# A change to a kernel

A Trainium2 kernel in Tile. Each change is traced through the code before it is run; then its result is given, and at the end why.

## The inputs

From the reference program:

~~~python
D_MODEL = 1024
BATCH = 1
SEQ = 1024
DEPTH = 1
HEAD_DIM = D_MODEL // 16
CONV_HEADS = 6
POOL_GROUPS = 4
SGU_HEADS = 6
CONV_W = CONV_HEADS * HEAD_DIM
POOL_W = POOL_GROUPS * HEAD_DIM
SGU_W = SGU_HEADS * HEAD_DIM
D_MIX = CONV_W + POOL_W + SGU_W
D_IN = 3 * CONV_W + POOL_W + 2 * SGU_W
CONV_K = 3
POOL_WINDOWS = (2, 4, 8, 16)
CHUNK = 128
N_EXPERTS = 32
N_GROUPS = 4
EXPERTS_PER_GROUP = N_EXPERTS // N_GROUPS
TOP_K = 2
D_FF = D_MODEL // 2
ROW_BLOCK = 128
ADA_CHUNKS = 6
DEEPNORM_ALPHA = (2 * DEPTH) ** 0.25
DEEPNORM_BETA = (8 * DEPTH) ** -0.25
LN_EPS = 1e-5
kernel_name = "hybrid_conv_pool_sgu_grouped_moe_deepnorm"
_drawn_inputs = setup_inputs
def setup_inputs(seed: int = 0) -> dict:
    key = jax.random.key(seed)
    ks = jax.random.split(key, 24)
    f32 = jnp.float32
    nrm = lambda k, shape, sc: jax.random.normal(k, shape, f32) * sc
    L, D = DEPTH, D_MODEL
    return {
        "x": nrm(ks[0], (BATCH, SEQ, D), 1.0),
        "c": nrm(ks[1], (BATCH, D), 1.0),
        "w_ada": nrm(ks[2], (L, D, ADA_CHUNKS * D), 0.5 * D ** -0.5),
        "b_ada": nrm(ks[3], (L, ADA_CHUNKS * D), 0.01),
        "w_in": nrm(ks[4], (L, D, D_IN), D ** -0.5),
        "conv_w": nrm(ks[5], (L, CONV_K, CONV_W), CONV_K ** -0.5),
        "conv_b": nrm(ks[6], (L, CONV_W), 0.01),
        "pool_w": nrm(ks[7], (L, POOL_GROUPS, HEAD_DIM, HEAD_DIM), HEAD_DIM ** -0.5),
        "pool_scale": 1.0 + nrm(ks[8], (L, POOL_W), 0.1),
        "sgu_ln_g": 1.0 + nrm(ks[9], (L, SGU_W), 0.01),
        "sgu_ln_b": nrm(ks[10], (L, SGU_W), 0.01),
        "sgu_w": nrm(ks[11], (L, SGU_HEADS, CHUNK, CHUNK), CHUNK ** -0.5),
        "sgu_b": 1.0 + nrm(ks[12], (L, SGU_HEADS, CHUNK), 0.01),
        "w_out": nrm(ks[13], (L, D_MIX, D), DEEPNORM_BETA * D_MIX ** -0.5),
        "ln1_g": 1.0 + nrm(ks[14], (L, D), 0.01),
        "ln1_b": nrm(ks[15], (L, D), 0.01),
        "w_router": nrm(ks[16], (D, N_EXPERTS), D ** -0.5),
        "b_router": nrm(ks[17], (N_EXPERTS,), 0.01),
        "w_gate": nrm(ks[18], (L, N_EXPERTS, D, D_FF), D ** -0.5),
        "w_up": nrm(ks[19], (L, N_EXPERTS, D, D_FF), D ** -0.5),
        "w_down": nrm(ks[20], (L, N_EXPERTS, D_FF, D), DEEPNORM_BETA * D_FF ** -0.5),
        "ln2_g": 1.0 + nrm(ks[21], (L, D), 0.01),
        "ln2_b": nrm(ks[22], (L, D), 0.01),
    }
def setup_inputs(seed=0):
    import zlib
    import numpy as np
    out = dict(_drawn_inputs(seed))
    spreads = {}
    factors = {'b_ada': 3.76,
     'conv_b': 23.793,
     'pool_scale': 6.601,
     'sgu_ln_g': 23.529,
     'sgu_ln_b': 37.513,
     'sgu_b': 25.058,
     'ln1_g': 4.267,
     'ln1_b': 4.443,
     'b_router': 5.821,
     'ln2_g': 170.983,
     'ln2_b': 172.814}
    for name, (base, spread) in spreads.items():
        noise = np.random.default_rng([zlib.crc32(name.encode()), seed]).standard_normal(out[name].shape)
        drawn = base * np.exp(spread * noise) if base else spread * noise
        out[name] = __import__('jax').numpy.asarray(drawn.astype(out[name].dtype))
    for name, factor in factors.items():
        out[name] = (out[name] * factor).astype(out[name].dtype)
    return out
~~~

## The kernel

This version passes the check below. Parts that the changes do not touch are left out, as marked.

~~~python
from contextlib import ExitStack
import concourse.bass as bass
import concourse.tile as tile
from concourse import mybir
from concourse._compat import with_exitstack
F32 = mybir.dt.float32
F32R = mybir.dt.float32r
BF = mybir.dt.bfloat16
I32 = mybir.dt.int32
U32 = mybir.dt.uint32
AF = mybir.ActivationFunctionType
OP = mybir.AluOpType
AX = mybir.AxisListType
PSUM = bass.MemoryType.PSUM
DRAM = bass.MemoryType.DRAM
P = 128
D = 1024
S = 1024
NT = S // P
KD = D // P
HD = 64
CW = 6 * HD
PW = 4 * HD
SW = 6 * HD
WINS = (2, 4, 8, 16)
NE = 32
NG = 4
EPG = NE // NG
FF = 512
KF = FF // P
ALPHA = 2.0 ** 0.25
EPS = 1e-5
NOTOK = 1 << 16
NOID = 2048
NR = 18
AHEAD, FADE = 9, 12
@with_exitstack
def hybrid_trunk(ctx: ExitStack, tc: tile.TileContext, x, c, w_ada, b_ada, w_in, conv_w, conv_b,
# ... lines 39 to 46 left out
    const = ctx.enter_context(tc.tile_pool(name="const", bufs=1))
    rp = ctx.enter_context(tc.tile_pool(name="rp", bufs=NR))
    qp = ctx.enter_context(tc.tile_pool(name="qp", bufs=12))
    sm = ctx.enter_context(tc.tile_pool(name="sm", bufs=2))
    zps = ctx.enter_context(tc.tile_pool(name="zps", bufs=3, space=PSUM))
    tps = ctx.enter_context(tc.tile_pool(name="tps", bufs=2, space=PSUM))
    dram = ctx.enter_context(tc.tile_pool(name="dram", bufs=1, space=DRAM))
    ctx.enter_context(tc.manual_schedule())
    def rt(shape, name, dt=F32):
        return rp.tile(shape, dt, tag="r", name=name)
    def qt(shape, name, dt=F32):
        return qp.tile(shape, dt, tag="q", name=name)
    def small(shape, name, dt=F32, bufs=2):
        return sm.tile(shape, dt, name=name, tag=name, bufs=bufs)
    def zp(name):
        return zps.tile([P, 2, 512], F32, tag="z", name=name)
    def tp(name):
        return tps.tile([P, 512], F32, tag="t", name=name)
    def flat(ps):
        return ps.rearrange("p a b -> p (a b)")
    def by_row(v, k):
        return v.rearrange("q (p k) -> q k p", k=k)
    def bcast(v, n):
        return bass.AP(tensor=v.tensor, offset=v.offset, ap=[[0, P], [1, n]])
# ... lines 71 to 73 left out
    def load_rows():
        for r0, v in ((0, b_ada[0:2 * D].rearrange("(b p) -> b p", p=P)), (16, conv_w.rearrange("j (b p) -> (j b) p", p=P)),
                      (25, conv_b.rearrange("(b p) -> b p", p=P)), (28, pool_scale.rearrange("(b p) -> b p", p=P)),
                      (30, sgu_ln_g[0].rearrange("(b p) -> b p", p=P)), (33, sgu_ln_b[0].rearrange("(b p) -> b p", p=P))):
            nc.scalar.dma_start(rows[r0:r0 + v.shape[0]], v)
# ... lines 79 to 81 left out
    ident = const.tile([P, P], F32, name="ident")
    nc.vector.tensor_scalar(ident, jp, 0.0, None, op0=OP.is_equal)
    upper = const.tile([P, P], BF, name="upper")
    nc.vector.tensor_scalar(upper, jp, 0.0, None, op0=OP.is_ge)
    before = const.tile([P, P], BF, name="before")
    nc.vector.tensor_scalar(before, jp, 0.0, None, op0=OP.is_gt)
    ones = const.tile([P, P], F32, name="ones")
    nc.vector.memset(ones, 1.0)
    ones_b = const.tile([P, P], BF, name="ones_b")
    nc.vector.memset(ones_b, 1.0)
    tid = const.tile([P, NT], I32, name="tid")
    nc.gpsimd.iota(tid, pattern=[[P, NT]], base=0, channel_multiplier=1)
    eid = const.tile([P, NE], F32, name="eid")
    nc.gpsimd.iota(eid, pattern=[[1, NE]], base=0, channel_multiplier=0,
                   allow_small_or_imprecise_dtypes=True)
    gkey = const.tile([P, NG], F32, name="gkey")
    nc.gpsimd.iota(gkey, pattern=[[-1, NG]], base=NG, channel_multiplier=0,
                   allow_small_or_imprecise_dtypes=True)
    rcnt = const.tile([P, 2, 16], F32, name="rcnt")
# ... lines 101 to 107 left out
    warm = const.tile([1, 1], F32, name="warm")
    eps = const.tile([P, 1], F32, name="eps")
# ... lines 110 to 112 left out
    cact = const.tile([P, KD], F32, name="cact")
    nc.scalar.activation(cact, ct_ps[:, :KD], AF.Silu)
    par = const.tile([P, 36], F32, name="par")
    def turn_rows():
        ps = tp("pt_ps")
        nc.tensor.transpose(ps[:, :36], rows, ident[:36, :36])
        nc.vector.tensor_copy(par, ps[:, :36])
        nc.vector.tensor_scalar(par[:, KD:2 * KD], par[:, KD:2 * KD], 1.0, None, op0=OP.add)
    pw = const.tile([P, 2, P], F32, name="pw")
    nc.gpsimd.memset(pw, 0.0)
    wr = const.tile([P, KD, NE], F32, name="wr")
    br = const.tile([P, NE], F32, name="br")
# ... lines 125 to 139 left out
    def turn_ws(sw_raw, g):
        ps = tp("ws_ps")
        for j in range(3):
            nc.tensor.transpose(ps[:, j * P:(j + 1) * P], sw_raw[:, 3 * g + j], ident)
        nc.vector.tensor_mul(wst[:, 3 * g:3 * g + 3], ps[:, :3 * P].rearrange("p (h t) -> p h t", t=P),
                             upper[:, None, :].to_broadcast([P, 3, P]))
    def gate_bias():
        ps = tp("gb_ps")
        for hd in range(6):
            h0 = HD * (hd % 2)
            nc.tensor.matmul(ps[h0:h0 + HD, hd // 2 * P:(hd // 2 + 1) * P], ones[:, 0:HD], wst[:, hd], start=True, stop=True)
        for j in range(3):
            nc.vector.scalar_tensor_tensor(bs[:, j], ps[:, j * P:(j + 1) * P], par[:, 33 + j:34 + j], bs[:, j],
                                           op0=OP.mult, op1=OP.add)
    table = dram.tile([(S + P) * NE, 2], I32, name="table")
    hrow = dram.tile([S, D], F32, name="hrow")
    acc_d = dram.tile([S, D], F32, name="acc_d")
    def clear_table():
        fill = qt([P, (S + P) * NE // P, 2], "fill", I32)
        nc.gpsimd.memset(fill[:, :, 0], NOTOK)
        nc.gpsimd.memset(fill[:, :, 1], 0)
        nc.gpsimd.dma_start(table.rearrange("(p j) w -> p (j w)", p=P), fill.rearrange("p j w -> p (j w)"))
    QC = D // 4
    cond = const.tile([P, 2, KD], F32, name="cond")
    xq, wq, ada_w = [], [], []
    def load_ada(g):
        for i in range(2):
            w = rt([P, 2, 4, QC], "ada_w")
            for h in range(2):
                c0 = h * D + g * QC
                nc.sync.dma_start(w[:, h], w_ada[4 * i * P:(4 * i + 4) * P, c0:c0 + QC].rearrange(
                    "(k p) c -> p k c", p=P))
            ada_w.append(w)
    def load_xq(g, half):
        if half == 0:
            xq.append(rt([P, 2, 4, QC], "x_q"))
        nc.sync.dma_start(xq[g][:, half], x[half * 512:half * 512 + 512, g * QC:(g + 1) * QC].rearrange(
            "(a p) c -> p a c", p=P))
    def load_wq(g):
        w = qt([P, 2, 3 * P], "w_q")
        nc.sync.dma_start(w, w_in[g * QC:(g + 1) * QC, V0:V0 + SW].rearrange("(k p) n -> p k n", p=P))
        wq.append(w)
    def make_cond(g):
        acc = qt([P, 2, QC], "acc0")
        for k in range(KD):
            w = ada_w[2 * g + k // 4][:, :, k % 4]
            if k == 0:
                nc.vector.tensor_scalar(acc, w, cact[:, 0:1], None, op0=OP.mult)
            else:
                nc.vector.scalar_tensor_tensor(acc, w, cact[:, k:k + 1], acc, op0=OP.mult, op1=OP.add)
            yield
# ... lines 191 to 206 left out
    def load_in(i):
        w = qt([P, KD, P], "w_in")
        c0 = order[i][2]
        nc.sync.dma_start(w, w_in[:, c0:c0 + P].rearrange("(k p) n -> p k n", p=P))
        return w
    def split_in(w):
        wh = qt([P, KD, P], "w_hi", F32R)
        nc.scalar.activation(wh, w, AF.Copy)
        wl = qt([P, KD, P], "w_lo", F32R)
        nc.vector.tensor_sub(wl, w, wh.bitcast(F32))
        return wh, wl
# ... lines 218 to 221 left out
    def load_quarter(g):
        load_ada(g)
        load_wq(g)
        load_xq(g, 0)
        load_xq(g, 1)
# ... lines 227 to 233 left out
    def make_h(half, k):
        ps = tp("xt_ps")
        for j in range(4):
            nc.tensor.transpose(ps[:, j * P:(j + 1) * P], xq[k // 2][:, half, j, k % 2 * P:(k % 2 + 1) * P], ident)
        hf = qt([P, 512], "hf")
        nc.scalar.activation(hf, ps, AF.Identity, scale=cond[:, 1, k:k + 1], bias=cond[:, 0, k:k + 1])
        o = (slice(None), k % 2, slice(half * 512, half * 512 + 512))
        nc.scalar.activation(hh[k // 2][o], hf, AF.Copy)
        nc.vector.tensor_sub(hl[k // 2][o], hf, hh[k // 2][o].bitcast(F32))
    def z_part(wh, wl, ps, k, h):
        rhh = hh[k // 2][:, k % 2, h * 512:(h + 1) * 512]
        rhl = hl[k // 2][:, k % 2, h * 512:(h + 1) * 512]
        nc.tensor.matmul(ps[:, h], wh, rhh, start=k == 0, stop=False)
        nc.tensor.matmul(ps[:, h], wh, rhl, start=False, stop=False)
        nc.tensor.matmul(ps[:, h], wl, rhh, start=False, stop=k == KD - 1)
    y = []
    def put_y(b, write):
        if not y:
            y.extend(rt([P, KD, 2 * P], f"y{i}") for i in range(4))
        for i in range(4):
            write(y[i][:, b], slice(2 * i * P, (2 * i + 2) * P))
    gc_sb, gb_sb, pool_in, mixed = {}, {}, {}, {}
    def conv(b, ps):
        pr = qt([P, S], "prod")
        nc.vector.tensor_mul(pr, ps, gc_sb[b])
        acc = qt([P, S], "conv")
        nc.scalar.activation(acc, pr, AF.Identity, scale=par[:, 22 + b:23 + b], bias=par[:, 25 + b:26 + b])
        for lag in (1, 2):
            q = 22 + b - 3 * lag
            nc.vector.scalar_tensor_tensor(acc[:, lag:], pr[:, :S - lag], par[:, q:q + 1], acc[:, lag:],
                                           op0=OP.mult, op1=OP.add)
        put_y(b, lambda o, sl: nc.vector.tensor_mul(o, acc[:, sl], gb_sb[b][:, sl]))
# ... lines 266 to 283 left out
    def pool_mix(b):
        ps = zp("pm_ps")
        for h in range(2):
            nc.tensor.matmul(ps[:, h], pw[:, b], pool_in[b][:, h * 512:(h + 1) * 512], start=True, stop=True)
        put_y(3 + b, lambda o, sl: nc.scalar.activation(o, flat(ps)[:, sl], AF.Copy, scale=par[:, 28 + b:29 + b]))
    vt, vn = {}, []
    v_mv = const.tile([P, NT, 2], F32, name="v_mv")
    def v_turn(t):
        ps = tp("v_ps")[:, :SW]
        for b in range(3):
            nc.tensor.transpose(ps[:, b * P:(b + 1) * P], vt[b][:, t * P:(t + 1) * P], ident)
        if t % 4 == 0:
            vn.append(rt([P, 4, SW], f"vn{t // 4}"))
        st = small([P, 6], "v_st")
        nc.vector.bn_stats(st, ps)
        nc.vector.bn_aggr(v_mv[:, t], st)
        nc.scalar.activation(vn[t // 4][:, t % 4], ps, AF.Copy)
    def v_norm(g):
        r = v_mv[:, 4 * g:4 * g + 4, 1]
        nc.scalar.activation(r, r, AF.Sqrt, bias=eps)
        nc.vector.reciprocal(r, r)
        for j in range(4):
            o, mv = vn[g][:, j], v_mv[:, 4 * g + j]
            nc.vector.tensor_scalar(o, o, mv[:, 0:1], mv[:, 1:2], op0=OP.subtract, op1=OP.mult)
    def sgu_mix(j):
        ps = zp("mix_ps")
        for n in range(NT):
            for h in range(2):
                hd = 2 * j + h
                nc.tensor.matmul(ps[h * HD:(h + 1) * HD, n // 4, (n % 4) * P:(n % 4 + 1) * P],
                                 vn[n // 4][:, n % 4, hd * HD:(hd + 1) * HD], wst[:, hd], start=True, stop=True)
        mixed[j] = qt([P, S], "mix")
        nc.vector.scalar_tensor_tensor(
            mixed[j].rearrange("p (n t) -> p n t", t=P), flat(ps).rearrange("p (n t) -> p n t", t=P),
            par[:, 30 + j:31 + j], bs[:, j:j + 1, :].to_broadcast([P, NT, P]), op0=OP.mult, op1=OP.add)
    g2row = const.tile([P, D], F32, name="g2row")
    later = {}
    def ada_rows(acc, i):
        ps = zp("ada_ps")
        for h in range(2):
            nc.tensor.matmul(ps[:, h], ones, acc[:, i * D + h * 512:i * D + (h + 1) * 512], start=True, stop=True)
        return flat(ps)
    def rest_of_ada():
        w = {}
        def load(i):
            if i < 2 * KD:
                j, k = 1 + i // KD, i % KD
                w[i] = rt([P, 2 * D], "ada_w")
                nc.sync.dma_start(w[i], w_ada[k * P:(k + 1) * P, j * 2 * D:(j + 1) * 2 * D])
        def begin(j):
            later[j] = rt([P, 2 * D], "ada_acc")
            nc.gpsimd.memset(later[j], 0.0)
            nc.gpsimd.dma_start(later[j][0:1], b_ada[None, j * 2 * D:(j + 1) * 2 * D])
# ... lines 337 to 348 left out
    def rows_first():
        later["g1"] = qt([P, D], "g1row")
        nc.scalar.activation(later["g1"], ada_rows(later[1], 0), AF.Copy)
        later["sh2"] = qt([P, D], "sh2")
        nc.scalar.activation(later["sh2"], ada_rows(later[1], 1), AF.Copy)
    def load_ln1():
        ln1 = later["ln1"] = rt([P, 2, D], "ln1")
        nc.gpsimd.dma_start(ln1[:, 0], bcast(ln1_g[0], D))
        nc.gpsimd.dma_start(ln1[:, 1], bcast(ln1_b[0], D))
    def rows_second():
        ln1 = later["ln1"]
        mod = later["mod"] = rt([P, 2, D], "mod")
        ps = ada_rows(later[2], 0)
        for h in range(2):
            nc.vector.scalar_tensor_tensor(mod[:, h], ps, 1.0, ln1[:, h], op0=OP.add, op1=OP.mult)
        nc.vector.tensor_add(mod[:, 1], mod[:, 1], later["sh2"])
        nc.scalar.activation(g2row, ada_rows(later[2], 1), AF.Copy)
        nc.scalar.activation(ln1, ln1, AF.Copy, scale=ALPHA)
    def finish(i, ps):
        kind, b, _ = order[i]
        if kind in ("gc", "gb", "v"):
            t = qt([P, S], kind)
            nc.scalar.activation(t, flat(ps), AF.Copy)
            {"gc": gc_sb, "gb": gb_sb, "v": vt}[kind][b] = t
        elif kind == "xc":
            conv(b, flat(ps))
        elif kind == "p":
            pool(b, flat(ps))
        else:
            put_y(5 + b, lambda o, sl: nc.vector.tensor_mul(o, flat(ps)[:, sl], mixed[b][:, sl]))
    ysp = {}
    def split_y(t, k0=0, k1=KD):
        if k0 == 0:
            ysp[t] = qt([P, KD, P], "y_hi", F32R), qt([P, KD, P], "y_lo", F32R)
        hi, lo = (v[:, k0:k1] for v in ysp[t])
        v = y[t // 2][:, k0:k1, t % 2 * P:(t % 2 + 1) * P]
        nc.scalar.activation(hi, v, AF.Copy)
        nc.vector.tensor_sub(lo, v, hi.bitcast(F32))
    woh, wol, wo_raw = [], [], []
    def load_wo(i):
        h, k = divmod(i, 4)
        w = qt([P, 2, 512], "wo_raw")
        nc.sync.dma_start(w, w_out[2 * k * P:(2 * k + 2) * P, h * 512:(h + 1) * 512].rearrange("(k p) n -> p k n", p=P))
        nc.vector.tensor_mul(w, w, later["g1"][:, None, h * 512:(h + 1) * 512].to_broadcast([P, 2, 512]))
        wo_raw.append(w)
    def split_wo(i):
        if i % 2 == 0:
            woh.append(rt([P, 4, 512], "woh", F32R))
            wol.append(rt([P, 4, 512], "wol", F32R))
        sl = slice(i % 2 * 2, i % 2 * 2 + 2)
        nc.scalar.activation(woh[-1][:, sl], wo_raw[i], AF.Copy)
        nc.vector.tensor_sub(wol[-1][:, sl], wo_raw[i], woh[-1][:, sl].bitcast(F32))
    zs3 = [zp("z_ps") for _ in range(3)]
    steps = [(h, k) for g in range(4) for h in range(2) for k in (2 * g, 2 * g + 1)]
    wq_split = {}
    def split_wq(g):
        hi, lo = qt([P, 2, 3 * P], "wq_hi", F32R), qt([P, 2, 3 * P], "wq_lo", F32R)
        nc.scalar.activation(hi, wq[g], AF.Copy)
        nc.vector.tensor_sub(lo, wq[g], hi.bitcast(F32))
        wq_split[g] = hi, lo
    def first_blocks(s):
        h, k = steps[s]
        hi, lo = wq_split[k // 2]
        for i in range(3):
            z_part(hi[:, k % 2, i * P:(i + 1) * P], lo[:, k % 2, i * P:(i + 1) * P], zs3[i], k, h)
    ada_steps = rest_of_ada()
    for _ in make_cond(0):
        pass
    load_quarter(3)
    split_wq(0)
    ahead = make_cond(1)
    for s in range(16):
        g, j = divmod(s, 4)
        make_h(*steps[s])
        for _ in range(2):
            next(ahead, None)
        if s:
            first_blocks(s - 1)
        if j == 2:
            for _ in ahead:
                pass
            if g < 3:
                split_wq(g + 1)
            if g < 2:
                ahead = make_cond(g + 2)
    raw[3] = load_in(3)
    raw[4] = load_in(4)
    first_blocks(15)
    sw_raw = load_params()
    next(ada_steps)
    split[3] = split_in(raw.pop(3))
    for i in range(3):
        finish(i, zs3[i])
    split[4] = split_in(raw.pop(4))
    raw[5] = load_in(5)
    clear_table()
    between = {(3, k): [lambda t=k: v_turn(t)] for k in range(KD)}
    between[4, 1] = [lambda: turn_ws(sw_raw, 0)]
    between[4, 4] = [lambda: turn_ws(sw_raw, 1)]
    between[5, 1] = [gate_bias]
    for b in range(2):
        between[nb - 3 + b, 3] = [lambda b=b: pool_mix(b)]
    between[nb - 2, 5] = [rows_second]
    for k in range(6):
        between.setdefault((nb - 1, k | 1), []).append(lambda k=k: split_wo(k))
    between[nb - 1, 5].append(lambda: split_y(0, 0, KD - 1))
    rows_due = None
    for i in range(3, nb):
        kind, b, _ = order[i]
        if i + 3 < nb:
            raw[i + 3] = load_in(i + 3)
        if i >= nb - 2:
            for k in range(4):
                load_wo(4 * (i - nb + 2) + k)
        if i == nb - 4:
            load_ln1()
        if kind == "u":
            sgu_mix(b)
        ps = zp("z_ps")
        for k in range(KD):
            for h in range(2):
                z_part(split[i][0][:, k], split[i][1][:, k], ps, k, h)
            for f in between.get((i, k), ()):
                f()
        del split[i]
        finish(i, ps)
        if i + 2 < nb:
            split[i + 2] = split_in(raw.pop(i + 2))
        if i in (3, 4):
            v_norm(i - 3)
        if rows_due == i:
            rows_first()
        for _ in range(2):
            if rows_due is None or i > rows_due:
                if next(ada_steps, None) == "rows":
                    rows_due = i + 1
                    break
    split_y(0, KD - 1, KD)
    for k in range(6, KD):
        split_wo(k)
    xres = {}
    def load_x(i):
        xres[i] = rt([P, 2, D], "x_res")
        nc.sync.dma_start(xres[i], x[2 * i * P:(2 * i + 2) * P].rearrange("(a p) d -> p a d", p=P))
    FIXED, BIG, DOUBLE, HALF = 4, 16, 4, P // 2
    PAIRS = (NE - BIG) // 2
    items = [(n,) for n in range(FIXED)]
    rest = [n for n in range(FIXED, BIG) if n != DOUBLE]
    rest.insert(1, DOUBLE)
    pairs = [(BIG + 2 * j, BIG + 2 * j + 1) for j in range(PAIRS)]
    for kind in "PBPBB" * 3 + "BPBBP":
        items.append((rest.pop(0),) if kind == "B" else pairs.pop(0))
    perm = const.tile([P, NE], I32, name="perm")
    place_of = {}
    def expert(n):
        if n not in place_of:
            place_of[n] = bass.ds(nc.sync.value_load(perm[0:1, n:n + 1], min_val=0, max_val=NE - 1), 1)
        return place_of[n]
    chunks, part_of = [], []
    for m in range(len(items) + 1):
        steps_ = [(w, h, m) for h in range(2) for w in (w_gate, w_up)] if m < len(items) else []
        at_ = 2 if m == 1 else len(steps_)
        steps_[at_:at_] = [(w_down, h, m - 1) for h in range(2)] if m else []
        for w, h, i in steps_:
            part = 1 + part_of[-1] if part_of else 0
            chunks += [(w, n, h) for n in items[i]]
            part_of += [part] * len(items[i])
    WHOLE = {items[0][0]} | set(range(BIG, NE))
    split_needed = [n not in WHOLE for _, n, _ in chunks]
    loaded = []
    over = {}
    def any_chunk(w, h, parts):
        t = parts[0]
        a = w.shape[1] // P // 2
        nc.gpsimd.indirect_dma_start(
            out=t, out_offset=None, in_=w.rearrange("e (p h a) n -> (e p h) (a n)", p=P, h=2, a=a),
            in_offset=bass.IndirectOffsetOnAxis(ap=over["w"][:, h:h + 1], axis=0))
        return split_tile(*parts)
    def load_chunk(queue=nc.sync):
        i = len(loaded)
        if i == len(chunks):
            return
        w, n, h = chunks[i]
        at = w[n:n + 1] if n < FIXED else w[expert(n)]
        t = rt([P, 2048], "w_raw")
        if w is w_down and n == EARLY:
            ld = queue.dma_start(t, at.rearrange("o (b p a) n -> p (o b) (a n)", b=2, p=P)[:, h])
        else:
            ld = queue.dma_start(t, at.rearrange("o (p a) n -> p (o a n)", p=P)[:, h * 2048:(h + 1) * 2048])
        if flow.last is not None:
            tc.add_manual_dep(ld.ins, flow.last.ins.name, mybir.DependencyInfo(
                mybir.DependencyClass.Sync, mybir.DependencyReason.DATA), reason="a short queue of loads")
        loaded.append(t)
        flow.used += 1
    def split_tile(w, wh=None, wl=None, later=False):
        if wh is None:
            wh = rt([P, 2048], "wh", F32R)
        nc.scalar.activation(wh, w, AF.Copy)
        if wl is None:
            wl = rt([P, 2048], "wl", F32R)
        def rest():
            nc.vector.tensor_sub(wl, w, wh.bitcast(F32))
        if later:
            return (wh, wl), rest
        rest()
        return wh, wl
    hrows, hts, bases = {}, {}, {}
    def project(t, ps, steps):
        hi, lo = ysp[t]
        for k, h in steps:
            wh, wl = (w[2 * h + k // 4][:, k % 4] for w in (woh, wol))
            nc.tensor.matmul(ps[:, h], hi[:, k], wh, start=k == 0, stop=False)
            nc.tensor.matmul(ps[:, h], hi[:, k], wl, start=False, stop=False)
            nc.tensor.matmul(ps[:, h], lo[:, k], wh, start=False, stop=k == KD - 1)
    def residual(t, ps):
        z = qt([P, D], "z1")
        st = small([P, 4], "n1_st", bufs=3)
        nm, sd = st[:, 1:2], st[:, 2:3]
        nc.vector.scalar_tensor_tensor(z, xres[t // 2][:, t % 2], ALPHA, flat(ps), op0=OP.mult, op1=OP.add,
                                       accum_out=st[:, 0:1])
        nc.vector.tensor_scalar(nm, st[:, 0:1], -1.0 / D, None, op0=OP.mult)
        h, xn = qt([P, D], "h2"), qt([P, D], "xn")
        nc.scalar.activation(h, z, AF.Square, bias=nm, accum_out=sd)
        nc.scalar.activation(sd, sd, AF.Sqrt, bias=eps, scale=1.0 / D)
        mod = later["mod"]
        nc.vector.scalar_tensor_tensor(xn, z, nm, mod[:, 0], op0=OP.add, op1=OP.mult)
        nc.vector.reciprocal(sd, sd)
        nc.vector.scalar_tensor_tensor(h, xn, sd, mod[:, 1], op0=OP.mult, op1=OP.add)
        hrows[t] = h
        nc.gpsimd.dma_start(hrow[t * P:(t + 1) * P], h)
        bases[t] = z, st
    def load_table(func):
        nc.scalar.activation(warm, eps[0:1], func)
    def store_base(t):
        (z, st), ln1 = bases.pop(t), later["ln1"]
        nc.vector.scalar_tensor_tensor(z, z, st[:, 1:2], ln1[:, 0], op0=OP.add, op1=OP.mult)
        nc.vector.scalar_tensor_tensor(z, z, st[:, 2:3], ln1[:, 1], op0=OP.mult, op1=OP.add)
        nc.gpsimd.dma_start(acc_d[t * P:(t + 1) * P], z)
    seen = const.tile([P, NE], BF, name="seen")
    nc.gpsimd.memset(seen, 0.0)
    spacer = const.tile([1, 1], F32, name="spacer")
    picks, places, logits, scatters = {}, {}, {}, []
    ids = const.tile([P, NE], I32, name="ids")
    ids_f = const.tile([P, NE], F32, name="ids_f")
    tabf = const.tile([P, NE], F32, name="tabf")
    nc.gpsimd.memset(tabf, float(NOID))
    slot = const.tile([P, P], BF, name="slot")
    nc.gpsimd.iota(slot, pattern=[[1, P]], base=0, channel_multiplier=0, allow_small_or_imprecise_dtypes=True)
    tpart = const.tile([P, NT, 2], F32, name="tpart")
# ... lines 598 to 601 left out
    GROUPS = [(0, 1, 2), (3, 4), (5, 6, 7)]
    GT = max(map(len, GROUPS))
    GROUP_OF = {t: g for g in GROUPS for t in g}
    def route_turn(t):
        h = hrows.pop(t)
        ht = qt([P, KD, P], "h2t")
        for g in range(2):
            ps = tp("h2t_ps")
            for j in range(4):
                nc.tensor.transpose(ps[:, j * P:(j + 1) * P], by_row(h, KD)[:, 4 * g + j], ident)
            nc.scalar.activation(ht[:, 4 * g:4 * g + 4], ps.rearrange("p (a b) -> p a b", b=P), AF.Copy)
        hts[t] = ht
    stack = const.tile([P, NE], F32, name="stack")
    nc.vector.tensor_reduce(stack, ident.rearrange("p (a e) -> p e a", e=NE), axis=AX.X, op=OP.add)
    lgt = {}
    def route_logits(t):
        ht = hts.pop(t)
        ps = tp("lt_ps")[:, :P]
        n = P // NE
        for k in range(KD):
            q = slice(k % n * NE, (k % n + 1) * NE)
            nc.tensor.matmul(ps[q], wr[:, k], ht[:, k], start=k < n, stop=k >= KD - n)
        lgt[t] = small([P, P], "lgt")
        nc.scalar.activation(lgt[t], ps, AF.Copy)
    def route_sum(t):
        ps = tp("lg_ps")[:, :NE]
        nc.tensor.matmul(ps, lgt.pop(t), stack, start=True, stop=True)
        g = GROUP_OF[t]
        if t == g[0]:
            logits[g] = small([P, GT, NE], "lg", bufs=1)
        nc.vector.tensor_add(logits[g][:, t - g[0]], ps, br)
# ... lines 633 to 639 left out
        def wide(v, k):
            return v.to_broadcast([P, n, k])
# ... lines 642 to 687 left out
    def route_place(g):
# ... lines 689 to 691 left out
        for j in range(n):
            earlier = [mask[:, i] for i in range(j)] + ([seen] if g[0] else [])
            nc.tensor.matmul(ps[:, j], before, mask[:, j], start=True, stop=not earlier)
            for i, e in enumerate(earlier):
# ... lines 696 to 706 left out
    def route_list(g):
        n = len(g)
        at, who = places[g][2:]
        ps = tp("tab_ps")[:, :NE]
        for i in range(4 * n):
            nc.tensor.matmul(ps, at[:, i // 2], who[:, i // 4, i // 2 % 2, i % 2], start=i == 0, stop=i == 4 * n - 1)
        if g[-1] < NT - 1:
            nc.vector.tensor_add(tabf, tabf, ps)
        else:
            nc.vector.tensor_add(ids_f, tabf, ps)
            nc.vector.tensor_copy(ids, ids_f)
    def route_store(g):
        n = len(g)
        di, pay = places.pop(g)[:2]
        for j in range(n):
            for q in range(2):
                nc.gpsimd.memset(spacer, 0.0)
                st = nc.gpsimd.indirect_dma_start(
                    out=table, out_offset=bass.IndirectOffsetOnAxis(ap=di[:, j, q:q + 1], axis=0),
                    in_=pay[:, j, q], in_offset=None)
                for o in scatters:
                    tc.declare_no_dep(st.ins, o.ins, reason="slots of other assignments")
                scatters.append(st)
# ... lines 730 to 732 left out
    def slots_used():
        return flow.used + flow.others
    def take(later=False):
        i = flow.taken
        flow.taken += 1
        if not split_needed[i]:
            return (loaded[i],)
        flow.used += 1
        return split_tile(loaded[i], later=later)
    def fill(reserve, queue=nc.sync):
        while (len(loaded) < len(chunks) and slots_used() + reserve < NR and
               (not flow.gone or len(loaded) - flow.gone < max(AHEAD, NR - len(loaded) // FADE))):
            load_chunk(queue)
    def parts_gone(last, n):
        flow.last = last
        for i in range(flow.gone, flow.gone + n):
            ready.pop(0)
            flow.used -= 1 + split_needed[i]
        flow.gone += n
        now = part_of[flow.gone] if flow.gone < len(chunks) else 0
        while (flow.taken < len(loaded) and part_of[flow.taken] - now < flow.lead and
               (not split_needed[flow.taken] or slots_used() + 1 < NR)):
            ready.append(take())
        fill(2)
    def keep_warm(n):
        ps = zp("warm_ps")
        for _ in range(n):
            nc.tensor.matmul(ps[:, 0], ident, g2row[:, 0:512], start=True, stop=True)
    EARLY = items[0][0]
    SIDES = (slice(0, HALF), slice(HALF, P))
    bound = S - 1
    early = {}
    def gather(idx, dst, rows=S):
        nc.gpsimd.indirect_dma_start(
            out=dst[0:idx.shape[0]], out_offset=None, in_=hrow[0:rows],
            in_offset=bass.IndirectOffsetOnAxis(ap=idx, axis=0), bounds_check=rows - 1, oob_is_err=False)
    def early_gather():
        at = early["ids"] = const.tile([HALF, 1], I32, name="early_ids")
        nc.vector.tensor_copy(at, tabf[0:HALF, EARLY:EARLY + 1])
        x_ = early["x"] = qt([P, D], "x_e")
        nc.scalar.activation(x_[0:HALF], g2row[0:HALF], AF.Copy, scale=0.0)
        gather(at, x_, GROUPS[-1][0] * P)
    def early_pad():
        ps = tp("pad_ps")
        nc.tensor.matmul(ps[:, 0:1], ones_b, seen[:, EARLY:EARLY + 1], start=True, stop=True)
        pad = small([1, 1], "e_pad", bufs=1)
        nc.vector.tensor_scalar(pad, ps[0:1, 0:1], float(HALF), 0.0, op0=OP.subtract, op1=OP.min)
        nc.vector.tensor_sub(seen[0:1, EARLY:EARLY + 1], seen[0:1, EARLY:EARLY + 1], pad)
    def early_turn():
        x_ = early.pop("x")
        xt = early["xt"] = qt([P, KD, HALF], "x_te")
        ps = tp("xe_ps")
        for j in range(KD):
            nc.tensor.transpose(ps[:, j * HALF:(j + 1) * HALF], by_row(x_, KD)[0:HALF, j], ident[0:HALF, 0:HALF])
        nc.scalar.activation(xt.rearrange("p a b -> p (a b)"), ps, AF.Copy)
    def gate_up_half(xt, ps, k, m, w):
        for k in range(k, k + 4):
            for i, sl in enumerate(SIDES):
                c0 = (k % 4) * 512 + i * 2 * P
                last = nc.tensor.matmul(ps[sl, m, 0:2 * P], xt[:, k], w[:, c0:c0 + 2 * P],
                                        start=k == 0, stop=k == KD - 1)
        return last
    def swiglu_half(ps):
        gh = qt([P, 2, 2 * P], "m_ghe")
        nc.scalar.activation(gh[:, 0], ps[:, 0, 0:2 * P], AF.Silu)
        nc.vector.tensor_mul(gh[:, 1], gh[:, 0], ps[:, 1, 0:2 * P])
        return gh[:, 1]
    def turn_half(h):
        ps = tp("mhe_ps")
        for j in range(2):
            nc.tensor.transpose(ps[:, j * P:(j + 1) * P], by_row(h, 2)[:, j], ident)
        ht = qt([P, 2, P], "m_hte")
        nc.scalar.activation(ht.rearrange("p a b -> p (a b)"), ps[:, 0:2 * P], AF.Copy)
        return ht
    def down_half(ht, ps, i, w):
        for a in range(2):
            for j, sl in enumerate(SIDES):
                last = nc.tensor.matmul(ps[sl, 0], ht[:, a, SIDES[i]], w[:, a * D + j * 512:a * D + j * 512 + 512],
                                        start=a + i == 0, stop=a + i == 2)
        return last
    def half_lists(v):
        ps = tp("hl_ps")
        for j in range(2):
            for sl in SIDES:
                nc.tensor.matmul(ps[sl, j:j + 1], ident[:, SIDES[j]], v, start=True, stop=True)
        return ps[:, 0:2]
    AHEAD_SPLIT = 2
    GU_ORDER = ((0, 0), (0, 1), (4, 0), (4, 1))
# ... lines 821 to 891 left out
    left = const.tile([P, 2, NE], F32, name="left")
    trips = const.tile([P, NE], F32, name="trips")
    trip_i = const.tile([P, 1], I32, name="trip_i")
    rowbase = const.tile([P, 3], F32, name="rowbase")
# ... lines 896 to 901 left out
    tie_c = const.tile([P, 1], F32, name="tie_c")
    eid_c = const.tile([P, 1], F32, name="eid_c")
    nc.gpsimd.iota(tie, pattern=[[-1, NE]], base=NE - 1, channel_multiplier=0, allow_small_or_imprecise_dtypes=True)
    nc.gpsimd.memset(tie[:, 0:FIXED], 0.0)
    nc.gpsimd.iota(tie_c, pattern=[[0, 1]], base=NE - 1, channel_multiplier=-1, allow_small_or_imprecise_dtypes=True)
    nc.gpsimd.iota(eid_c, pattern=[[0, 1]], base=0, channel_multiplier=1, allow_small_or_imprecise_dtypes=True)
    place_ids = const.tile([P, NE], I32, name="place_ids")
    wts = const.tile([P, NE], F32, name="wts")
    pair_ids = const.tile([P, PAIRS], I32, name="pair_ids")
    pair_wts = const.tile([P, PAIRS], F32, name="pair_wts")
    upper_ids = const.tile([P, PAIRS], I32, name="upper_ids")
# ... lines 913 to 915 left out
    def rank_experts():
# ... lines 917 to 922 left out
        nc.vector.scalar_tensor_tensor(key, cnt, float(NE), tie, op0=OP.mult, op1=OP.add)
        for n in range(FIXED):
            nc.vector.memset(key[:, n:n + 1], float((4 * S + FIXED - n) * NE))
        key_c = small([NE, 1], "k_keyc", bufs=1)
        nc.vector.scalar_tensor_tensor(key_c, ps[0:NE, NE:NE + 1], float(NE), tie_c[0:NE], op0=OP.mult, op1=OP.add)
        nc.vector.scalar_tensor_tensor(key_c, eid_c[0:NE], float(FIXED), key_c, op0=OP.is_ge, op1=OP.mult)
        own = small([NE, 1], "k_own", bufs=1)
        nc.vector.tensor_scalar(own, eid_c[0:NE], float(FIXED), None, op0=OP.is_lt)
        top = small([NE, 1], "k_top", bufs=1)
        nc.vector.tensor_scalar(top, eid_c[0:NE], float(-NE), float((4 * S + FIXED) * NE), op0=OP.mult, op1=OP.add)
        nc.vector.scalar_tensor_tensor(key_c, own, top, key_c, op0=OP.mult, op1=OP.add)
        scr = work[0:NE, 1, NE:2 * NE]
# ... lines 935 to 941 left out
    def place_experts(cnt, diag):
# ... lines 943 to 945 left out
        at = small([P, 1], "o_at")
        nc.vector.tensor_scalar(at, ps[:, DOUBLE:DOUBLE + 1], float(P * NE), None, op0=OP.add)
        cap = left[:, 1]
        nc.vector.tensor_scalar(cap, ps[:, NE:2 * NE], float(BIG), float(-HALF), op0=OP.is_ge, op1=OP.mult)
        two = work[:, 1, 2 * NE:3 * NE]
        nc.vector.tensor_scalar(two, ps[:, NE:2 * NE], float(DOUBLE), float(P), op0=OP.is_equal, op1=OP.mult)
        nc.vector.scalar_tensor_tensor(cap, cap, float(P), two, op0=OP.add, op1=OP.add)
        nc.vector.tensor_sub(left[:, 0], cnt, cap)
        over["at"] = at
    def entries(at):
        ti = small([P, 1], "o_ti", I32)
        nc.vector.tensor_add(ti, at, rowbase[:, 2:3])
        tb = small([P, 2], "o_tb", I32)
        nc.gpsimd.indirect_dma_start(out=tb, out_offset=None, in_=table,
                                     in_offset=bass.IndirectOffsetOnAxis(ap=ti, axis=0))
        over["t"] = tb
    def turn_lists(v):
        ps = tp("lt_ps")
        nc.tensor.transpose(ps[0:NE, 0:P], v, ident)
        t = work[0:NE, 2]
        nc.vector.tensor_copy(t, ps[0:NE, 0:P])
        return t
    def sort_lists(t, by_place, by_pair):
        ps = tp("ls_ps")
        nc.tensor.matmul(ps[:, 0:NE], t, onto, start=True, stop=True)
        nc.vector.tensor_copy(place_f, ps[:, 0:NE])
        nc.vector.tensor_copy(by_place, place_f)
        two = place_f[:, BIG:].rearrange("p (j i) -> p i j", i=2)
        nc.vector.tensor_copy(by_pair[0:HALF], two[0:HALF, 0])
        second = work[:, 4, 0:PAIRS]
        nc.vector.tensor_copy(second, two[:, 1])
        return second
    def shift_pairs(second, *by_pair):
        ps = tp("sh_ps")
        nc.tensor.matmul(ps[HALF:P, 0:PAIRS], ident[:, 0:HALF], second, start=True, stop=True)
        for v in by_pair:
            nc.vector.tensor_copy(v[HALF:P], ps[HALF:P, 0:PAIRS])
    def most_left():
        v8 = small([P, 8], "o_v8")
# ... lines 985 to 999 left out
    def count_trips():
        nc.vector.tensor_scalar(trips, left[:, 0], 0.0, None, op0=OP.is_gt)
        for m in range(1, S // P):
            nc.vector.scalar_tensor_tensor(trips, left[:, 0], float(m * P), trips, op0=OP.is_gt, op1=OP.add)
        tot = small([P, 1], "o_tot")
        nc.vector.tensor_reduce(tot, trips, axis=AX.X, op=OP.add)
        nc.vector.tensor_copy(trip_i, tot)
    def weight_rows(ef):
        at = small([P, 1], "o_at")
        nc.vector.tensor_scalar(at, ef[:, 0:1], float(2 * P), None, op0=OP.mult)
        wi = small([P, 2], "o_wi", I32)
        nc.vector.tensor_scalar(wi, rowbase[:, 0:2], at, None, op0=OP.add)
        over["w"] = wi
    seq = [(m, i) for m, it in enumerate(items) for i in range(2 if it == (DOUBLE,) else 1)]
    def pair_of(b):
        it = items[b[0]]
        return (it[0] - BIG) // 2 if len(it) > 1 else None
    def is_whole(b):
        return b != "x" and items[b[0]][0] in WHOLE
    def slots(b):
        j = pair_of(b)
        if j is not None:
            return pair_ids[:, j:j + 1]
        if b[1]:
            return over["t"][:, 0:1]
        n = items[b[0]][0]
        return (ids if n < FIXED else place_ids)[:, n:n + 1]
    def weights(b):
        j = pair_of(b)
        if j is not None:
            return pair_wts[:, j:j + 1]
        if b[1]:
            return over["t"].bitcast(F32)[:, 1:2]
        n = items[b[0]][0]
        return tab.bitcast(F32)[:, n, 1:2] if n < FIXED else wts[:, n:n + 1]
    xs, hs = {}, {}
    def turn_part(e, src, g):
        whole = is_whole(e)
        if g == 0:
            xs[e] = ((qt([P, KD, P], "x_t"),) if whole else
                     (qt([P, KD, P], "x_hi", F32R), qt([P, KD, P], "x_lo", F32R)))
        hi = xs[e][0]
# ... lines 1042 to 1050 left out
    def gate_up_part(e, ps, k, m, part):
        hi, lo = xs[e]
        wh, wl = part
        for k in range(k, k + 4):
            o = slice((k % 4) * 512, (k % 4 + 1) * 512)
            nc.tensor.matmul(ps[:, m], hi[:, k], wh[:, o], start=k == 0, stop=False)
            nc.tensor.matmul(ps[:, m], hi[:, k], wl[:, o], start=False, stop=False)
            last = nc.tensor.matmul(ps[:, m], lo[:, k], wh[:, o], start=False, stop=k == KD - 1)
        return last
    def columns(parts):
        return zip((slice(0, P),) if len(parts) == 1 else (slice(0, HALF), slice(HALF, P)), parts)
    def gate_up_whole(e, ps, k, m, parts):
        xt, = xs[e]
        for k in range(k, k + 4):
            o = slice((k % 4) * 512, (k % 4 + 1) * 512)
            for sl, (w,) in columns(parts):
                last = nc.tensor.matmul(ps[sl, m], xt[:, k, sl], w[:, o], start=k == 0, stop=k == KD - 1)
        return last
    def down_whole(ht, ps, i, parts):
        for k in (2 * i, 2 * i + 1):
            for h in range(2):
                o = slice((k % 2) * D + h * 512, (k % 2) * D + h * 512 + 512)
                for sl, (w,) in columns(parts):
                    last = nc.tensor.matmul(ps[sl, h], ht[:, k, sl], w[:, o], start=k == 0, stop=k == KF - 1)
        return last
    def swiglu(e, ps):
        gh = qt([P, 2, FF], "m_gh")
        g, h = gh[:, 0], gh[:, 1]
        nc.scalar.activation(g, ps[:, 0], AF.Silu)
        nc.vector.tensor_mul(h, g, ps[:, 1])
        hs[e] = h
    def turn_h(e):
        h = hs.pop(e)
        ps = tp("mh_ps")
        for j in range(KF):
            nc.tensor.transpose(ps[:, j * P:(j + 1) * P], by_row(h, KF)[:, j], ident)
        if is_whole(e):
            ht = qt([P, KF, P], "m_ht")
            nc.scalar.activation(ht.rearrange("p a b -> p (a b)"), ps, AF.Copy)
            return ht
        hl_ = qt([P, 2, KF, P], "m_hl", F32R)
        hi, lo = hl_[:, 0], hl_[:, 1]
        nc.scalar.activation(hi.rearrange("p a b -> p (a b)"), ps, AF.Copy)
        nc.vector.tensor_sub(lo.rearrange("p a b -> p (a b)"), ps, hi.rearrange("p a b -> p (a b)").bitcast(F32))
        return hi, lo
    def down_part(hl_, ps, i, part):
        hi, lo = hl_
        wh, wl = part
        for k in (2 * i, 2 * i + 1):
            for h in range(2):
                o = slice((k % 2) * D + h * 512, (k % 2) * D + h * 512 + 512)
                nc.tensor.matmul(ps[:, h], hi[:, k], wh[:, o], start=k == 0, stop=False)
                nc.tensor.matmul(ps[:, h], hi[:, k], wl[:, o], start=False, stop=False)
                last = nc.tensor.matmul(ps[:, h], lo[:, k], wh[:, o], start=False, stop=k == KF - 1)
        return last
    def scattered(b):
        j = pair_of(b)
        return [slots(b)] if j is None else [pair_ids[0:HALF, j:j + 1], upper_ids[:, j:j + 1]]
    def give(ps, wgt, places):
        o = qt([P, D], "m_o")
        nc.vector.scalar_tensor_tensor(o, flat(ps), wgt, g2row, op0=OP.mult, op1=OP.mult)
        for idx in places:
            nc.gpsimd.indirect_dma_start(
                out=acc_d, out_offset=bass.IndirectOffsetOnAxis(ap=idx, axis=0), in_=o[0:idx.shape[0]], in_offset=None,
                bounds_check=bound, oob_is_err=False, compute_op=OP.add)
    def scale_half(ps):
        o = qt([P, D // 2], "m_oe")
        for i, sl in enumerate(SIDES):
            nc.vector.tensor_mul(o[sl], ps[sl, 0], g2row[sl, i * 512:(i + 1) * 512])
        return o
    def give_half(ps, j):
        nc.vector.tensor_copy(half_wts, half_lists(tab.bitcast(F32)[:, EARLY, 1:2]))
        for i, o in enumerate((early.pop("o"), scale_half(ps))):
            nc.vector.tensor_scalar(o, o, half_wts[:, i:i + 1], None, op0=OP.mult)
            nc.gpsimd.indirect_dma_start(
                out=acc_d.rearrange("s (h n) -> (s h) n", h=2),
                out_offset=bass.IndirectOffsetOnAxis(ap=half_ids[:, i:i + 1], axis=0), in_=o, in_offset=None,
                bounds_check=2 * S - 1, oob_is_err=False, compute_op=OP.add)
    sent = [0]
    ln2 = []
    def load_ln2():
        ln2.append(rt([P, 2, D], "ln2"))
        nc.sync.dma_start(ln2[0][:, 0], bcast(ln2_g[0], D))
        nc.sync.dma_start(ln2[0][:, 1], bcast(ln2_b[0], D))
    def gather_to(q):
        while sent[0] < min(q, len(seq)):
            gather(slots(seq[sent[0]]), xg[sent[0] % 3])
            sent[0] += 1
    def turn_blocks(m, g):
        for b in seq:
            if b[0] == m:
                turn_part(b, xg[seq.index(b) % 3], g)
    gather(upper_ids[:, 0:1], xg[2])
    gather_to(3)
    ranks, lists = [], []
    half_ids = const.tile([P, 2], I32, name="half_ids")
    half_wts = const.tile([P, 2], F32, name="half_wts")
    upper_c = const.tile([P, 1], F32, name="upper_c")
    nc.vector.tensor_scalar(upper_c, eid_c, float(HALF), None, op0=OP.is_ge)
    ht = turn_half(early.pop("h"))
    ranks.extend(rank_experts())
    po = zp("d_ps")
    for i in range(2):
        down_half(ht, po, i, loaded[6 + i])
    first[0][1]()
    place_experts(*ranks)
    first[1][1]()
    for g in range(2):
        turn_blocks(0, g)
    early["o"] = scale_half(po)
    ready += pre + [w for w, _ in first]
    fill(0)
    route_store(GROUPS[-1])
    tab = const.tile([P, NE, 2], I32, name="tab")
    nc.gpsimd.dma_start(tab, table[0:P * NE].rearrange("(p e) w -> p e w", p=P))
    def tab_weights():
        w = work[:, 5, 0:NE]
        nc.vector.tensor_copy(w, tab.bitcast(F32)[:, :, 1])
        lists.append(turn_lists(w))
    steps_between = {
        (0, 0): lambda: entries(over.pop("at")),
        (0, 1): lambda: lists.append(turn_lists(ids_f)),
        (0, 2): lambda: nc.vector.tensor_scalar(half_ids, half_lists(ids_f[:, EARLY:EARLY + 1]), 2.0, upper_c,
                                                op0=OP.mult, op1=OP.add),
        (0, 3): lambda: lists.append(sort_lists(lists.pop(), place_ids, pair_ids)),
        (1, 0): lambda: shift_pairs(lists.pop(), pair_ids, upper_ids),
        (1, 1): tab_weights,
        (1, 2): lambda: lists.append(sort_lists(lists.pop(), wts, pair_wts)),
        (1, 3): lambda: shift_pairs(lists.pop(), pair_wts),
    }
    done = []
    for m in range(len(items)):
        nxt = m + 1 < len(items)
        now = [b for b in seq if b[0] == m]
        ps = [zp("gu_ps") for _ in now]
        def gate_up(i):
            parts = ready[:len(items[m])]
            for b, p in zip(now, ps):
                last = (gate_up_half(xs[b][0][:, :, SIDES[1]], p, *GU_ORDER[i], parts[0][0]) if m == 0 else
                        gate_up_whole(b, p, *GU_ORDER[i], parts) if is_whole(b) else
                        gate_up_part(b, p, *GU_ORDER[i], parts[0]))
            if i == 3:
                for b, p in zip(now, ps):
                    if m == 0:
                        hs[b] = swiglu_half(p)
                    else:
                        swiglu(b, p)
            parts_gone(last, len(parts))
        def down(blocks, turned, between=None):
            it = items[blocks[0][0]]
            whole = is_whole(blocks[0])
            po = [zp("d_ps") for _ in blocks]
            for i in range(2):
                parts = ready[:len(it)]
                for p, v in zip(po, turned):
                    last = (down_half(v, p, i, parts[0][0]) if it == items[0] else
                            down_whole(v, p, i, parts) if whole else down_part(v, p, i, parts[0]))
                if i == 0 and between:
                    between()
                parts_gone(last, len(parts))
            for b, p in zip(blocks, po):
                if it == items[0]:
                    give_half(p, 1)
                else:
                    give(p, weights(b), scattered(b))
        def small_step(i):
            if (m, i) in steps_between:
                steps_between[m, i]()
        gate_up(0)
        small_step(0)
        gather_to(sum(b[0] <= m for b in seq) + 3)
        flow.lead = 3 if nxt else 4
        if m:
            turned = [turn_half(hs.pop(b)) if m == 1 else turn_h(b) for b in done]
        gate_up(1)
        small_step(1)
        if m == 1:
            down(done, turned)
        if nxt:
            turn_blocks(m + 1, 0)
        flow.lead = 3
        gate_up(2)
        small_step(2)
        if nxt:
            turn_blocks(m + 1, 1)
        gate_up(3)
        small_step(3)
        if m == 1:
            count_trips()
        if m > 1:
            final = []
            down(done, turned, None if nxt else lambda: final.extend(turn_h(b) for b in now))
        if not nxt:
            load_ln2()
            down(now, final)
        done = now
    trip = nc.values_load(trip_i[0:1, 0:1], min_val=0, max_val=S * 2 // P - 1)
    sets = [[rt([P, 2048], n, d) for n, d in (("w_raw", F32), ("wh", F32R), ("wl", F32R))] for _ in range(4)]
    sets = iter(sets + sets[:2])
    with tc.For_i(0, trip, 1):
        ef = most_left()
        weight_rows(ef)
        t = over["t"]
        gather(t[:, 0:1], xg[0])
        for g in range(2):
            turn_part("x", xg[0], g)
        ps = zp("gu_ps")
        for k, m in GU_ORDER:
            gate_up_part("x", ps, k, m, any_chunk((w_gate, w_up)[m], k // 4, next(sets)))
        swiglu("x", ps)
        hl_ = turn_h("x")
        po = zp("d_ps")
        for i in range(2):
            down_part(hl_, po, i, any_chunk(w_down, i, next(sets)))
        give(po, t.bitcast(F32)[:, 1:2], [t[:, 0:1]])
    ln2 = ln2[0]
    zt = []
    for t in range(NT):
        if t % 2 == 0:
            zt.append(rt([P, 2, D], "z2"))
        nc.sync.dma_start(zt[-1][:, t % 2], acc_d[t * P:(t + 1) * P])
    mv2 = const.tile([P, NT, 2], F32, name="mv2")
    def first_stats(t):
        z, mv = zt[t // 2][:, t % 2], mv2[:, t]
        st = small([P, 2, 6], "n2_st")
        for h in range(2):
            nc.vector.bn_stats(st[:, h], z[:, h * 512:(h + 1) * 512])
        nc.vector.bn_aggr(mv, st)
        nc.vector.tensor_scalar(mv[:, 0:1], mv[:, 0:1], -1.0, None, op0=OP.mult)
        nc.scalar.activation(mv[:, 1:2], mv[:, 1:2], AF.Sqrt, bias=eps)
    def mean(t):
        scr = qt([P, D], "scr")
        nc.scalar.activation(scr, zt[t // 2][:, t % 2], AF.Copy, scale=-1.0 / D, accum_out=mv2[:, t, 0:1])
    def deviation(t):
        mv = mv2[:, t]
        scr = qt([P, D], "scr")
        nc.scalar.activation(scr, zt[t // 2][:, t % 2], AF.Square, bias=mv[:, 0:1], accum_out=mv[:, 1:2])
        nc.scalar.activation(mv[:, 1:2], mv[:, 1:2], AF.Sqrt, bias=eps, scale=1.0 / D)
    def affine(t):
        z, mv = zt[t // 2][:, t % 2], mv2[:, t]
        nc.vector.reciprocal(mv[:, 1:2], mv[:, 1:2])
        nc.vector.scalar_tensor_tensor(z, z, mv[:, 0:1], ln2[:, 0], op0=OP.add, op1=OP.mult)
        w = D // 2 if t == NT - 1 else D
        for o in range(0, D, w):
            sl = slice(o, o + w)
            nc.vector.scalar_tensor_tensor(z[:, sl], z[:, sl], mv[:, 1:2], ln2[:, 1, sl], op0=OP.mult, op1=OP.add)
            nc.sync.dma_start(out[t * P:(t + 1) * P, sl], z[:, sl])
    first_stats(0)
    mean(1)
    for t in range(NT):
        if t + 1 < NT:
            deviation(t + 1)
        if t + 2 < NT:
            mean(t + 2)
        affine(t)
_INS = ["x", "c", "w_ada", "b_ada", "w_in", "conv_w", "conv_b", "pool_w", "pool_scale", "sgu_ln_g", "sgu_ln_b",
        "sgu_w", "sgu_b", "w_out", "ln1_g", "ln1_b", "w_router", "b_router", "w_gate", "w_up", "w_down",
        "ln2_g", "ln2_b"]
def kernel(**inputs):
    import numpy as _np
    import concourse.bacc as _bacc
    from concourse.bass_utils import run_bass_kernel_spmd as _run
    nc = _bacc.Bacc("TRN2", target_bir_lowering=False, num_devices=1)
    arrays, args = {}, {}
    for name in _INS:
        a = _np.ascontiguousarray(inputs[name])
        arrays[f"in_{name}_dram"] = a
        args[name] = nc.dram_tensor(f"in_{name}_dram", a.shape, mybir.dt.from_np(a.dtype), kind="ExternalInput").ap()
    out = nc.dram_tensor("out_0_dram", (1, S, D), F32, kind="ExternalOutput").ap()
# ... lines 1320 to 1324 left out
~~~

## The check

Each version is built for the chip and then run in the instruction-level simulator with its race detector on. The run must end, and the outputs must be finite and agree with the reference within bounds. A version can fail by a data race, a semaphore race, a deadlock, NaN or inf, wrong values, a read of memory that it has not written, or a refusal by the build. The simulator fills memory that was never written with NaN and refuses most reads of bytes that still belong to an earlier tile. Tile gives a tile its slot at its first write; tiles of one tag take their slots in the order in which the code first writes them, while other ready work may be reordered; a deadlock over slots is found when the kernel is built.

## Change 1, to the kernel above

~~~diff
--- before.py
+++ after.py
@@ -490,13 +490,13 @@
     def load_x(i):
         xres[i] = rt([P, 2, D], "x_res")
         nc.sync.dma_start(xres[i], x[2 * i * P:(2 * i + 2) * P].rearrange("(a p) d -> p a d", p=P))
-    FIXED, BIG, DOUBLE, HALF = 4, 16, 4, P // 2
+    FIXED, BIG, DOUBLE, HALF = 3, 16, 3, P // 2
     PAIRS = (NE - BIG) // 2
     items = [(n,) for n in range(FIXED)]
     rest = [n for n in range(FIXED, BIG) if n != DOUBLE]
     rest.insert(1, DOUBLE)
     pairs = [(BIG + 2 * j, BIG + 2 * j + 1) for j in range(PAIRS)]
-    for kind in "PBPBB" * 3 + "BPBBP":
+    for kind in "PBBPBPBBPBPBBPBBPBBBP":
         items.append((rest.pop(0),) if kind == "B" else pairs.pop(0))
     perm = const.tile([P, NE], I32, name="perm")
     place_of = {}
~~~

### Trace

1. The diff has two hunks.
   - `FIXED` goes 4→3 and `DOUBLE` 4→3, with `BIG` 16 and `HALF` 64 kept. This touches `items`, `rest`, `seq`, the choice of weight address in `load_chunk`, the columns used in ranking, and the index tile that `slots` picks.
   - The kind string is replaced. This touches the order of `items`, hence of `chunks`, and the rotation of the gathers over `xg[0..2]`. No shape or pool tag changes.

2. Does the string match the lists? `rest` is 4..15 (12 entries), and `rest.insert(1, DOUBLE)` gives [4, 3, 5, ..., 15], 13 entries. The new string has 21 letters: P at positions 1, 4, 6, 9, 11, 14, 17 and 21, so 8 P and 13 B. Both `pop(0)` streams end exactly empty. Every place 0..31 appears once.

3. Do the ranking values keep the fixed experts on top? `key[:, n]` becomes (4096+3-n)*32, and `top` is -32*e + 4099*32, the same number for e = n. `own` uses `is_lt 3`, and `key_c` keeps the rest by `is_ge 3`. Both sides agree. Place 3 then holds the fullest unfixed expert, and `two` gives it 256 rows through `is_equal DOUBLE`. The printed part of `rank_experts` is consistent; its other lines are left out.

4. The trip bound: `max_val=S * 2 // P - 1` is 15 and does not depend on `FIXED`. The printed arithmetic shows no new problem.

5. The item order: before, items 0..3 were (0,),(1,),(2,),(3,), and item 4 was (16,17). Now items 0..2 are fixed, item 3 is (16,17), item 4 is (4,), item 5 is (3,) taken twice in `seq`, and item 6 is (18,19). So `seq` starts (0,0),(1,0),(2,0),(3,0),(4,0),(5,0),(5,1).

6. The gathers before the loop: `gather_to(3)` sends seq[0..2]. `slots` returns `ids[:, n:n+1]` for n = 0, 1, 2, all below `FIXED`, and `route_list` writes `ids` for the last group. On the printed indices these three are sound.

7. The gather in trip m=0: the order is `gate_up(0)`, `small_step(0)`, then `gather_to(sum(b[0] <= m for b in seq) + 3)`. The sum is 1, so the argument is 4 and seq[3] is sent into `xg[0]`. In the old code seq[3] was item (3,), with n = 3 < 4, and used `ids`. Now `pair_of((3, 0))` sees `items[3] = (16, 17)` and returns j = 0, so `slots` returns `pair_ids[:, 0:1]`, all 128 partitions.

8. Who has written `pair_ids` by then? The lower half comes from `nc.vector.tensor_copy(by_pair[0:HALF], two[0:HALF, 0])` in `sort_lists`, issued at (0, 3). The upper half comes from `shift_pairs(lists.pop(), pair_ids, upper_ids)` at (1, 0). Only (0, 0), which is `entries`, has run before the m=0 gather. Each engine is in program order under `manual_schedule`, and a dependence is drawn from accesses already traced, so the later write waits for this read and cannot feed it. The gather therefore reads the index column before both printed writes.

9. Could an initial fill cover it? Lines 913 to 915, just after the declaration of `upper_ids`, are left out. `gather(upper_ids[:, 0:1], xg[2])` before the loop and the never-shifted lower half of `upper_ids` call for an initial fill of that tile. Nothing printed needs or shows one for `pair_ids`, whose two halves are both written later. If a fill existed, the gather would skip or fetch the wrong rows, `sent` would advance past seq[3] so it is never repeated, and `turn_blocks(3, ...)` would use wrong tokens: wrong values instead.

10. Trip m=1: the sum is 2, so seq[4] = (4,) is sent after (1, 0), and `place_ids` was written at (0, 3). That is sound. m=2 sends seq[5], the double's first tile, by `place_ids[:, 3]`. m=3 sends seq[6], `over["t"]`, from `entries` at (0, 0). These hold.

11. The weight loads: the chunks of item 3 start at index 4+6+6 = 16, where they started at a fixed expert before, and item 4's began at 22. Now chunk 16 calls `expert(16)`, which reads `perm`. The writer lies in left-out lines of `place_experts`, and the earlier fills are partly left out, so whether chunk 16 is loaded before ranking stays open. If it were, it would be another early read of the same kind.

12. Weighing: the string, keys and caps close. The lookahead of three blocks needs four leading blocks served from `ids`, and only three remain. The `pair_ids` read ahead of its first write holds on every schedule. The forecast is a read of unwritten memory, with wrong values second should an unseen fill exist.

Verdict before the run: it reads memory that it has not written, or goes out of bounds (chance of passing: 3 in 100).

### Result

The version read memory that it had not written, or went out of bounds.

~~~text
RuntimeError: Attempt to read data for sbuf tensor pair_ids_2936 (id: 352) accessed memory that's uninitialized
~~~

## Trying a fix

Step 8 found it: `pair_ids_2936` in the message is the `pair_ids` tile whose column 0 the m=0 `gather_to` reads. Block `(3, 0)` must be gathered after `small_step(0)` of m=1; `turn_blocks(3, ...)` needs it only in m=2.

~~~diff
--- before.py
+++ after.py
@@ -1219,5 +1219,6 @@
         gate_up(0)
         small_step(0)
-        gather_to(sum(b[0] <= m for b in seq) + 3)
+        if m:
+            gather_to(sum(b[0] <= m for b in seq) + 3)
         flow.lead = 3 if nxt else 4
         if m:
~~~

In m=1 the limit is 5, so `seq[3]` and `seq[4]` go into `xg[0]` and `xg[1]`, both already turned, after `shift_pairs` and the `place_ids` write. Later limits are unchanged, and no tile is added. The open risk is chunk 16: if an unprinted early `fill` calls `expert(16)` before ranking, `perm` is the next unwritten read. The message naming `pair_ids` first makes that less likely. Chance of passing: 86 in 100.

The patched version passed the check.

The run confirms that sending `seq[3]` in trip 1 is enough in the simulator; the patched version was not run on a chip. The patch cures the fault, because both writers of `pair_ids` now precede the read. It gives up one trip of lookahead for that block: trip 1 sends two gathers, while `FIXED`, `DOUBLE` and the new string stay. The `perm` read that the forecast feared, a risk resting on left-out lines, did not fail.

## Why change 1 failed

A gather must be issued after the writes that are to supply the indices it reads. The rule comes from the check and from the code's order: outside the `For_i` loop, a read traced before its writer cannot receive the writer's data.

Before the change, four leading fixed items protected this line. Block `(3, 0)` took its indices from `ids`, which `route_list` had written before the loop.

A chip would be harmed too (not run): the gather would use leftover indices, and `sent[0]` moves past `seq[3]`, so the block is never fetched again and pair (16, 17) would compute on wrong rows.

The trace in hindsight. Steps 7 and 8 decided it. The counts recompute: 8 P and 13 B in 21 letters, 13 entries in `rest`, (4096+3-n)*32, a trip bound of 15, chunk 16 from 4+6+6, and 256 rows for the double. One detail is false: step 1 says that the diff has two hunks, but it has one hunk with two changed places, which does not affect the forecast.

Step 9 rested on left-out lines 913 to 915; the message settles that the column was not wholly filled before the gather. Step 8's statement that each engine runs in program order under `manual_schedule` was an assumption about the builder, and the message fits it. Step 11 left open whether chunk 16 reads `perm` before ranking. The patched version has the same chunks and passed, so in the simulator that is no fault; the writer is still not shown. Step 3 also leaned on left-out lines of `rank_experts`.

To carry over. When a change reorders work items or shortens the leading run that needs no late-computed index, work out for each lookahead gather which index tile it selects, and check that every part of the tile that the gather reads is written before it.
